# A change to a kernel

A Trainium2 kernel in Tile. Each change is traced through the code before it is run; then its result is given, and at the end why.

## The inputs

From the reference program:

~~~python
D_MODEL = 1024
BATCH = 1
SEQ = 1024
DEPTH = 1
DEC_BATCH = 1
DEC_SEQ = 512
PAST_LEN = 128
HEAD_DIM = 64
A_HEADS = D_MODEL // 128
A_KV_HEADS = 2
A_GROUP = A_HEADS // A_KV_HEADS
B_HEADS = D_MODEL // 128
D_FF = 4 * D_MODEL
GRID_W = 64
Q_BLOCK = 128
NA_WIN_ROWS = 8
NA_WIN_COLS = 16
ROPE_THETA = 10000.0
AXIS_ROPE_DIM = HEAD_DIM // 2
EPS = 1e-6
NEG_INF = -1e30
A_Q_W = A_HEADS * HEAD_DIM
A_KV_W = A_KV_HEADS * HEAD_DIM
B_W = B_HEADS * HEAD_DIM
W_IN_SPLITS = (A_Q_W, A_KV_W, A_KV_W, B_W, B_W, B_W, D_MODEL, D_MODEL)
W_IN_COLS = sum(W_IN_SPLITS)
kernel_name = "gated_gqa_axialrope_natten_encoder"
_drawn_inputs = setup_inputs
def setup_inputs(seed: int = 0) -> dict:
    key = jax.random.key(seed)
    ks = jax.random.split(key, 16)
    f32 = jnp.float32
    nrm = lambda k, shape, s: jax.random.normal(k, shape, f32) * s
    return {
        "x_prompt": nrm(ks[0], (BATCH, SEQ, D_MODEL), 1.0),
        "x_sample": nrm(ks[1], (DEC_BATCH, DEC_SEQ, D_MODEL), 1.0),
        "norm_mix_g": 1.0 + nrm(ks[2], (DEPTH, D_MODEL), 0.02),
        "w_in": nrm(ks[3], (DEPTH, D_MODEL, W_IN_COLS), D_MODEL ** -0.5),
        "a_q_norm_g": 1.0 + nrm(ks[4], (DEPTH, HEAD_DIM), 0.02),
        "a_k_norm_g": 1.0 + nrm(ks[5], (DEPTH, HEAD_DIM), 0.02),
        "b_rel_pos_bias": nrm(ks[6], (DEPTH, B_HEADS, 2 * NA_WIN_ROWS - 1, 2 * NA_WIN_COLS - 1), 0.1),
        "w_proj_a": nrm(ks[7], (DEPTH, A_Q_W, D_MODEL), A_Q_W ** -0.5),
        "w_proj_b": nrm(ks[8], (DEPTH, B_W, D_MODEL), B_W ** -0.5),
        "w_out": nrm(ks[9], (DEPTH, D_MODEL, D_MODEL), D_MODEL ** -0.5),
        "norm_mlp_g": 1.0 + nrm(ks[10], (DEPTH, D_MODEL), 0.02),
        "w_mlp_up": nrm(ks[11], (DEPTH, D_MODEL, D_FF), D_MODEL ** -0.5),
        "w_mlp_down": nrm(ks[12], (DEPTH, D_FF, D_MODEL), D_FF ** -0.5),
        "norm_final_g": 1.0 + nrm(ks[13], (D_MODEL,), 0.02),
    }
def setup_inputs(seed=0):
    import zlib
    import numpy as np
    out = dict(_drawn_inputs(seed))
    spreads = {}
    factors = {'norm_mix_g': 8.0,
     'a_q_norm_g': 8.0,
     'a_k_norm_g': 8.0,
     'b_rel_pos_bias': 6.806,
     'norm_mlp_g': 9.531,
     'norm_final_g': 7.466}
    for name, (base, spread) in spreads.items():
        noise = np.random.default_rng([zlib.crc32(name.encode()), seed]).standard_normal(out[name].shape)
        drawn = base * np.exp(spread * noise) if base else spread * noise
        out[name] = __import__('jax').numpy.asarray(drawn.astype(out[name].dtype))
    for name, factor in factors.items():
        out[name] = (out[name] * factor).astype(out[name].dtype)
    return out
~~~

## The kernel

This version passes the check below. Parts that the changes do not touch are left out, as marked.

~~~python
from contextlib import ExitStack
from functools import partial
import numpy as np
import concourse.bass as bass
import concourse.tile as tile
from concourse import mybir
from concourse.masks import make_identity
from concourse._compat import with_exitstack
F32 = mybir.dt.float32
F32R = mybir.dt.float32r
BF16 = mybir.dt.bfloat16
AF = mybir.ActivationFunctionType
ALU = mybir.AluOpType
AX = mybir.AxisListType
P = 128
D = 1024
NC8 = D // P
HD = 64
GRID_W = 64
# ... lines 20 to 28 left out
NTB = BT // P
# ... lines 30 to 48 left out
def encoder(ctx: ExitStack, tc: tile.TileContext, xs, outs, w):
    nc = tc.nc
    dram = ctx.enter_context(tc.tile_pool(name="dram", bufs=1, space=bass.MemoryType.DRAM))
    cst = ctx.enter_context(tc.tile_pool(name="cst", bufs=1))
    sml = ctx.enter_context(tc.tile_pool(name="sml", bufs=8))
# ... lines 54 to 60 left out
    sgp = mix.enter_context(tc.tile_pool(name="sgp", bufs=2))
    s8l = mix.enter_context(tc.tile_pool(name="s8l", bufs=NLEFT))
    pbig = mix.enter_context(tc.tile_pool(name="pbig", bufs=2, space=bass.MemoryType.PSUM))
    pmm = mix.enter_context(tc.tile_pool(name="pmm", bufs=4, space=bass.MemoryType.PSUM))
    hd = dram.tile([NTOK, D], F32, name="hd")
    hnd = dram.tile([NTOK, D], F32, name="hnd")
    def phase(name, bufs=2):
        return tc.tile_pool(name=name, bufs=bufs, reuse_waits="tile")
# ... lines 69 to 71 left out
        return slot(shape, dt, name, True)
    def mm(name):
        return pmm.tile([P, 512], F32, tag="mm", name=name)
    def big(name):
        return pbig.tile([P, 1024], F32, tag="big", name=name)
    ident = cst.tile([P, P], F32, name="ident")
    make_identity(nc, ident)
    gtab = cst.tile([P, 5, HD], F32, name="gtab")
    mhalf = cst.tile([P, 48], F32, name="mhalf")
    nc.vector.memset(mhalf, -0.5)
    shifted = dram.tile([16, 8, 24, 48], F32, name="shifted")
    biases = dram.tile([8, 16, 8, 16, 48], F32, name="biases")
    def row_bcast(dst, src, n, rep=1):
        return nc.sync.dma_start(dst, bass.AP(tensor=src.tensor, offset=src.offset, ap=[[0, P], [0, rep], [1, n]]))
    def setup_tables():
        gq = sgp.tile([P, 512], F32, tag="sg", name="gq", bufs=2)[:, 0:HD].rearrange("p (o d) -> p o d", o=1)
        tc.keep_in_program_order(row_bcast(gq, w["a_q_norm_g"], HD))
        tc.keep_in_program_order(row_bcast(gtab[:, 4:5, :], w["a_k_norm_g"], HD))
# ... lines 90 to 112 stand in the diff
        r = rstd(ss[:, 0:1], 1, D, nm, True)
        def spread():
            for q in range(2):
# ... lines 116 to 129 stand in the diff
            nc.tensor.transpose(pt[:, i % 8 * P : (i % 8 + 1) * P], ident, ident)
    pads = []
    def load_pad():
        pad = sgp.tile([P, 512], F32, tag="sg", name="pad", bufs=2)[0:24, :].rearrange("p (h c) -> p h c", h=8)
        pads.append(pad)
        nc.gpsimd.memset(pad, 0.0)
        nc.sync.dma_start(pad[4:19, :, 16:47], w["b_rel_pos_bias"][0].rearrange("h r c -> r h c"))
    def setup_bias():
        pad = pads.pop()
        for c in range(16):
            nc.sync.dma_start(shifted[c].rearrange("h r j -> r h j"), pad[:, :, 15 - c : 63 - c])
    def bias_row(r):
        nc.sync.dma_start(biases[r], shifted[:, :, 7 - r : 23 - r, :])
    def rstd(ss, n, width, name, pin=False):
        m = sml.tile([P, 8], F32, tag="ms", name=f"ms_{name}")
        op = nc.vector.tensor_scalar(m[:, :n], ss, 1.0 / width, EPS, op0=ALU.mult, op1=ALU.add)
        if pin:
            tc.keep_in_program_order(op)
        r = sml.tile([P, 8], F32, tag="rs", name=f"rs_{name}")
        nc.gpsimd.tensor_tensor(r[:, :n], m[:, :n], mhalf[:, :n], op=ALU.pow)
        return r
    def split(hi, lo, src, pin=False):
        op = nc.scalar.activation(hi, src, AF.Copy)
        if pin:
            tc.keep_in_program_order(op)
        n = src.shape[1]
        cut = [0, n // 2, n] if n % 2 == 0 else [0, n]
        for a, b in zip(cut, cut[1:]):
            op = nc.vector.tensor_tensor(lo[:, a:b], src[:, a:b], hi[:, a:b].bitcast(F32), op=ALU.subtract)
            if pin:
                tc.keep_in_program_order(op)
# ... lines 161 to 164 left out
    def warm_table(func, after, nm):
        d = sml.tile([P, 4], F32, tag="wt", name=f"wt{nm}", bufs=2)[:, 0:1]
        nc.scalar.activation(d, after, func)
    win = w["w_in"][0]
    def load_cols(src, off, ncol, name, alloc=None, pin=False, hold=None):
# ... lines 170 to 176 left out
        for k0 in range(0, nk, kp):
# ... lines 178 to 181 left out
            if pin:
                tc.keep_in_program_order(op)
# ... lines 184 to 193 left out
            cut = partial(split, hi[:, kk : kk + kn, :], lo[:, kk : kk + kn, :], rv, pin)
# ... lines 195 to 202 left out
    def flush(pin=False):
        while pending:
            op = pending.pop(0)()
            if pin:
                tc.keep_in_program_order(op)
    def norm_load(x, tt, pool, nm, bufs=2, pin=False):
        xt = pool.tile([P, D], F32, tag="xt", name=f"xt{nm}", bufs=bufs)
        op = nc.sync.dma_start(xt, x[tt * P : (tt + 1) * P, :])
        if pin:
            tc.keep_in_program_order(op)
        return xt
    def norm_tile(src, gb, pool, nm, tag="xn", bufs=2, pin=False, between=None):
        xn = pool.tile([P, D], F32, tag=tag, name=f"xn{nm}", bufs=bufs)
        ss = sml.tile([P, 8], F32, tag="ss", name=f"ss{nm}")
        op = nc.scalar.activation(xn, src, AF.Square, accum_out=ss[:, 0:1])
        if pin:
            tc.keep_in_program_order(op)
        r = rstd(ss[:, 0:1], 1, D, nm, pin)
        if between is not None:
            between()
        op = nc.vector.scalar_tensor_tensor(xn, src, r[:, 0:1], gb, op0=ALU.mult, op1=ALU.mult)
        if pin:
            tc.keep_in_program_order(op)
        return xn
    def norm_to(xn, src, gb, nm):
        ss = sml.tile([P, 8], F32, tag="ss", name=f"ss{nm}")
        nc.scalar.activation(xn, src, AF.Square, accum_out=ss[:, 0:1])
        r = rstd(ss[:, 0:1], 1, D, nm)
        nc.vector.scalar_tensor_tensor(xn, src, r[:, 0:1], gb, op0=ALU.mult, op1=ALU.mult)
        return xn
    def transpose_tile(xn, dest, j, nm, pin=False, between=()):
        pt = big(f"pt{nm}")
        for c in range(NC8):
            nc.tensor.transpose(pt[:, c * P : (c + 1) * P], xn[:, c * P : (c + 1) * P], ident)
        view = [
            (
                pt[:, q * 512 : (q + 1) * 512].rearrange("p (c t) -> p c t", t=P),
# ... lines 240 to 244 left out
        for src, hi, lo in view:
            op = nc.scalar.activation(hi, src, AF.Copy)
            if pin:
                tc.keep_in_program_order(op)
        for i, (src, hi, lo) in enumerate(view):
            for step in between[i : i + 1]:
                step()
            op = nc.vector.tensor_tensor(lo, src, hi.bitcast(F32), op=ALU.subtract)
            if pin:
                tc.keep_in_program_order(op)
# ... lines 255 to 265 left out
    def pair_t(nm, j, tiles, B, banks, tmp):
        b11, b21, b12, b22 = banks
        for halves, t in (((b11, b21), tiles[0]), ((b12, b22), tiles[1])):
            for c in range(NC8):
                nc.tensor.transpose(
                    halves[c // 4][:, (c % 4) * P : (c % 4 + 1) * P], t[:, c * P : (c + 1) * P], ident
                )
        cols = slice(j * P, (j + 1) * P)
        def v(t):
            return t.rearrange("p (k c) -> p k c", c=P)
        def hi(i, src):
            nc.scalar.activation(B[i][:, 0, :, cols], v(src), AF.Copy)
        def lo(i, src, eng=nc.vector):
# ... lines 279 to 282 left out
        nc.scalar.activation(y1, b12, AF.Copy)
# ... lines 284 to 300 left out
    class Trunk:
# ... lines 302 to 308 left out
        def p0(self, tt, pool, gb, xt=None, between=None):
            nm = f"{self.N}_{tt}"
            if xt is None:
                xt = norm_load(self.x, tt, pool, nm)
            return norm_tile(xt, gb, pool, nm, pin=self.t0 + tt in (1, 2), between=between)
        def stat(self, tt, pool, xt, pin=False, xn=None):
            nm = f"{self.N}_{tt}"
            if xn is None:
                xn = pool.tile([P, D], F32, tag="xn", name=f"xn{nm}", bufs=2)
            ss = sml.tile([P, 8], F32, tag="ss", name=f"ss{nm}")
            op = nc.scalar.activation(xn, xt, AF.Square, accum_out=ss[:, 0:1])
            if pin:
                tc.keep_in_program_order(op)
            return xn, xt, rstd(ss[:, 0:1], 1, D, nm, pin)
        def scale(self, st, gb):
            xn, xt, r = st
            op = nc.vector.scalar_tensor_tensor(xn, xt, r[:, 0:1], gb, op0=ALU.mult, op1=ALU.mult)
            tc.keep_in_program_order(op)
            return xn
        def p0_t(self, tt, xn, between=(), pin=False):
            tb, j = divmod(tt, 4)
            if tb not in self.xhl:
# ... lines 331 to 342 stand in the diff
                for src, (q, c), g in half:
                    tc.keep_in_program_order(
                        nc.vector.scalar_tensor_tensor(
                            lo[q][:, c, 0:P], src, g, hi[q][:, c, 0:P].bitcast(F32), op0=ALU.mult, op1=ALU.subtract
                        )
                    )
                if half[0][1] == (0, 0):
                    between()
            self.ready = 1
        def xh(self, tb, c):
            return self.xhl[tb][0][c // 4][:, c % 4, :]
        def xl(self, tb, c):
            return self.xhl[tb][1][c // 4][:, c % 4, :]
    def run(tr, nxt, first):
        N, x, T, NT, NB = tr.N, tr.x, tr.T, tr.NT, tr.NB
        xh, xl = tr.xh, tr.xl
        rows = T // GRID_W
        halves = rows // 8
        vd = dram.tile([T, 8, P], F32, name=f"vd{N}")
        zg = [dram.tile([D, T], F32, name=f"zg{N}_{i}") for i in range(2)]
# ... lines 363 to 365 left out
        def gate(goff, dst, c0=0, c1=NC8):
            nxt_w = load_cols(win, goff + c0 * P, P, f"g{N}_{goff}_{c0}")
            yield
            for c in range(c0, c1):
# ... lines 370 to 373 left out
                for tb in range(NB):
                    nm = f"{N}_{goff}_{c}_{tb}"
                    g_ = mm(f"gps{nm}")
                    for k in range(NC8):
                        mm3(g_, wg[k][0], wg[k][1], xh(tb, k), xl(tb, k), k == 0, k == NC8 - 1)
                        if k + 1 < NC8:
# ... lines 380 to 383 left out
                    sg = sgp.tile([P, 512], F32, tag="sg", name=f"sg{nm}", bufs=2)
                    nc.scalar.activation(sg, g_, AF.Tanh, scale=0.5)
                    nc.scalar.dma_start(dst[c * P : (c + 1) * P, tb * 512 : tb * 512 + 512], sg)
                    yield
        def finish_o(o, n, dst, pool, nm):
            t = pool.tile([HD, 512], F32, tag="ot", name=f"ot_{nm}", bufs=1)
            nc.scalar.activation(t[:, :n], o[HD:P, :n], AF.Copy)
# ... lines 391 to 393 left out
        def load_a(g):
            wh, wl, rq = [], [], []
            for kb in range(2):
                wh.append(slot([P, 4, 384], F32R, f"wgh{N}_{g}_{kb}"))
                wl.append(slot([P, 4, 384], F32R, f"wgl{N}_{g}_{kb}"))
                raw = rawp.tile([P, 1024], F32, tag="raw", name=f"rawq{N}_{g}_{kb}")
                rv = raw.rearrange("p (k c) -> p k c", c=256)
                nc.sync.dma_start(
                    rv,
                    win[kb * 512 : (kb + 1) * 512, 256 * g : 256 * g + 256].rearrange("(k p) c -> p k c", p=P),
                )
                rq.append(rv)
            for kb in range(2):
                split(wh[kb][:, :, 0:256], wl[kb][:, :, 0:256], rq[kb])
# ... lines 408 to 414 left out
            for kb in range(2):
                split(wh[kb][:, :, 256:384], wl[kb][:, :, 256:384], rv[:, kb * 4 : kb * 4 + 4, :])
            return wh, wl
        def load_v(g, alloc, pin=False, hold=None):
            return load_cols(win, 1792 + 256 * g, 256, f"v{N}_{g}", alloc, pin, hold)
        early = {}
        for g in range(2):
            with phase(f"phR{N}_{g}") as ph:
                xn_of = {}
                fresh = g == 0 and tr.ready < NT
                if fresh and not first:
                    xn_to = {
                        tr.ready + 1 - i: ph.tile([P, D], F32, tag=f"xn{i}", name=f"xn{N}_{tr.ready + 1 - i}", bufs=1)
                        for i in range(2)
                    }
                    xt = norm_load(x, tr.ready, ph, f"{N}_{tr.ready}")
                    xt1 = norm_load(x, tr.ready + 1, ph, f"{N}_{tr.ready + 1}")
                    room = [ph.tile([P, NC8, 256], F32R, tag="wv", name=f"wv{N}_{i}", bufs=2) for i in range(2)]
                    gb = ph.tile([P, 1, D], F32, tag="gb", name=f"gb{N}", bufs=1)
                    row_bcast(gb, w["norm_mix_g"], D)
# ... lines 435 to 443 stand in the diff
                    xt_of[tr.ready + 1] = xt1
                if first and fresh:
                    wh = [slot([P, 4, 384], F32R, f"wgh{N}_{g}_{kb}") for kb in range(2)]
                    wl = [slot([P, 4, 384], F32R, f"wgl{N}_{g}_{kb}") for kb in range(2)]
                    src = {}
                    def load_q(kb):
                        raw = rawp.tile([P, 1024], F32, tag="raw", name=f"rawq{N}_{g}_{kb}")
                        rv = raw.rearrange("p (k c) -> p k c", c=256)
                        tc.keep_in_program_order(
                            nc.sync.dma_start(
                                rv, win[kb * 512 : (kb + 1) * 512, 0:256].rearrange("(k p) c -> p k c", p=P)
                            )
                        )
                        src["q", kb] = rv, slice(0, 256)
                    load_q(0)
                    load_q(1)
                    x1 = norm_load(x, 1, ph, f"{N}_1", pin=True)
                    raw = rawp.tile([P, 1024], F32, tag="raw", name=f"rawkv{N}_{g}")
                    rv = raw.rearrange("p (k c) -> p k c", c=P)
                    for i, off in enumerate((512, 640)):
                        tc.keep_in_program_order(
                            nc.sync.dma_start(
                                rv[:, :, 64 * i : 64 * i + 64],
                                win[:, off : off + 64].rearrange("(k p) c -> p k c", p=P),
                            )
                        )
                    for kb in range(2):
                        src["kv", kb] = rv[:, kb * 4 : kb * 4 + 4, :], slice(256, 384)
                    x23 = slot([P, 2, D], F32, f"x23{N}", True)
# ... lines 473 to 481 stand in the diff
                            tc.keep_in_program_order(
                                eng.tensor_tensor(
                                    wl[kb][:, a, cs], s_[:, a], wh[kb][:, a, cs].bitcast(F32), op=ALU.subtract
                                )
                            )
# ... lines 487 to 498 stand in the diff
                    hi_of("kv", 1)
                    lo_of("kv", 1)
                    def second_tile():
                        tr.p0_t(1, xn_of.pop(1))
                        st = tr.stat(2, ph, xt_of[2], True)
                        gb_spread()
                        xn_of[2] = tr.scale(st, gb)
                        st_of[3] = tr.stat(3, ph, xt_of[3], True)
                        spread_tables()
                else:
                    wh, wl = early.pop("a") if early else load_a(g)
                if g == 0 and first:
                    spread_tables = setup_tables()
                if early:
                    wv = early.pop("v")
                elif fresh and not first:
                    wv = load_v(g, lambda s_, d_, n_: room.pop(0))
                else:
                    v_cut = [] if first and fresh else None
                    wv = load_v(g, lambda s_, d_, n_: ph.tile(s_, d_, tag="wv", name=n_, bufs=2), first and fresh, v_cut)
# ... lines 519 to 522 left out
                r0 = tr.ready
# ... lines 524 to 527 left out
                def heads_t(tt):
                    nm = f"{N}_{g}_{tt}"
                    pt = big(f"pq{nm}")[:, :384].rearrange("p (b q) -> p b q", q=P)
                    rrf = rr_of.pop(tt).rearrange("p h d -> p (h d)")
                    for b in range(3):
                        nc.tensor.transpose(pt[:, b, :], rrf[:, b * P : (b + 1) * P], ident)
                    ts_ = slice(tt * P, (tt + 1) * P)
                    half = (slice(0, HD), slice(HD, P))
                    nc.scalar.activation(kT[:, 0, ts_], pt[:, 2, :], AF.Copy)
                    for e in range(2):
                        nc.scalar.activation(qT[e][half[e], :, ts_], pt[half[e], 0:2, :], AF.Copy)
                    nc.vector.tensor_tensor(kT[:, 1, ts_], pt[:, 2, :], kT[:, 0, ts_].bitcast(F32), op=ALU.subtract)
                    for e in range(2):
                        nc.vector.tensor_tensor(
                            qT[e][half[1 - e], :, ts_],
                            pt[half[e], 0:2, :],
# ... lines 544 to 546 left out
                def values(tt):
                    tb, j = divmod(tt, 4)
                    nm = f"{N}_{g}_{tt}"
                    js = slice(j * P, (j + 1) * P)
                    zv = mm(f"zv{nm}")[:, :256]
                    for k in range(NC8):
                        mm3(zv, xh(tb, k)[:, js], xl(tb, k)[:, js], wv[k][0], wv[k][1], k == 0, k == NC8 - 1)
                    vt = ph.tile([P, 4, P], F32R, tag="vt", name=f"vt{nm}", bufs=2)
                    zv4 = zv.rearrange("p (h d) -> p h d", d=HD)
                    nc.scalar.activation(vt[:, :, 0:HD], zv4, AF.Copy)
# ... lines 557 to 561 left out
                for tt in range(NT):
                    tb, j = divmod(tt, 4)
                    nm = f"{N}_{g}_{tt}"
                    def next_tile():
                        tr.p0_t(tt + 1, xn_of.pop(tt + 1))
                        if first and tt == 1:
                            xn_of[3] = tr.scale(st_of.pop(3), gb)
                        flush_heads()
                    to_come = fresh and first and tt > 0 and tr.ready <= tt + 1 < NT
                    in_z = first and to_come and tt > 0
                    if to_come and not in_z:
                        next_tile()
                    if fresh and not first and r0 + 2 <= tt + 4 < NT:
                        xt_of[tt + 4] = norm_load(x, tt + 4, ph, f"{N}_{tt + 4}")
                    rt = ph.tile([P, 2, HD], F32, tag="rt", name=f"rt{nm}", bufs=3)
                    op = nc.sync.dma_start(rt, w["rope"][tt * P : (tt + 1) * P])
                    if first and fresh and tt < 2:
                        tc.keep_in_program_order(op)
                    z = mm(f"z{nm}")[:, :384]
                    js = slice(j * P, (j + 1) * P)
# ... lines 582 to 587 stand in the diff
                            xl(tb, k)[:, js],
                            wh[k // 4][:, k % 4, cs],
                            wl[k // 4][:, k % 4, cs],
                            k == 0,
                            k == NC8 - 1,
                        )
                        if opening and (cs.start, k) == (256, 0):
                            second_tile()
                        if first and fresh and (tt, k) in ((1, 2), (2, 0)):
                            v_cut.pop(0)()
                        if in_z and k == (5 if tt == 1 else 2):
                            next_tile()
                    if tt >= 2:
                        values(tt - 2)
                        heads_t(tt - 2)
                    sq = ph.tile([P, 5, HD], F32, tag="sq", name=f"sq{nm}", bufs=1)
                    zq = z[:, :320].rearrange("p (h d) -> p h d", d=HD)
                    ss = sml.tile([P, 8], F32, tag="ss", name=f"ssA{nm}")
# ... lines 606 to 609 left out
                    if ahead_:
                        for t_ in list(xn_of):
                            tr.p0_t(t_, xn_of.pop(t_), pin=True)
                        for t_ in list(st_of):
                            xn_of[t_] = tr.scale(st_of.pop(t_), gb)
                    def rotate(tt, nm, z, zq, r, rt, pin):
                        t = ph.tile([P, 5, HD], F32, tag="t", name=f"t{nm}", bufs=2)
                        for i in range(5):
                            op = nc.vector.scalar_tensor_tensor(
                                t[:, i, :], zq[:, i, :], r[:, i : i + 1], gtab[:, i, :], op0=ALU.mult, op1=ALU.mult
                            )
                            if pin:
                                tc.keep_in_program_order(op)
                        nc.scalar.activation(vhl[:, tt, 0:HD], z[:, 320:384], AF.Copy)
# ... lines 624 to 630 left out
                        for e in range(2):
                            nc.gpsimd.tensor_tensor(
                                u4[:, :, :, e],
                                t4[:, :, :, 1 - e],
                                S4[:, :, :, e].to_broadcast([P, 5, HD // 2]),
                                op=ALU.mult,
                            )
                        nc.vector.tensor_tensor(t, t, rt[:, 0:1, :].to_broadcast([P, 5, HD]), op=ALU.mult)
# ... lines 639 to 642 left out
                    heads.append(partial(rotate, tt, nm, z, zq, r, rt, first and fresh and tt < 2 or ahead_))
# ... lines 644 to 646 left out
                    if fresh and not first and t_ < NT:
                        xn = xn_to.pop(t_, None)
                        if xn is None:
                            xn = ph.tile([P, D], F32, tag=f"xn{5 - t_ & 1}", name=f"xn{N}_{t_}", bufs=1)
                        st_of[t_] = tr.stat(t_, ph, xt_of.pop(t_), xn=xn)
# ... lines 652 to 666 left out
            with phase(f"phA{N}_{g}") as ph:
                units = [(h, qb) for h in range(4) for qb in range(NB)]
                PP = {}
                def s_tile(u, j):
# ... lines 671 to 675 left out
                    for kb in range(NB):
                        ks = slice(kb * 512, kb * 512 + 512)
                        nc.tensor.matmul(s[:, ks], lhs, kT[:, 0, ks], start=True, stop=False)
                        nc.tensor.matmul(s[:, ks], lhs, kT[:, 1, ks], start=False, stop=True)
                    nm_ = sml.tile([P, 1], F32, tag="nm", name=f"nm{nm}")
                    nc.vector.tensor_reduce(nm_, s, axis=AX.X, op=ALU.max, negate=True)
                    p = ph.tile([P, T], F32, tag="P", name=f"p{nm}", bufs=8)
                    l = sml.tile([P, 1], F32, tag="l", name=f"l{nm}")
                    nc.scalar.activation(p, s, AF.Exp, bias=nm_, accum_out=l)
                    rl = sml.tile([P, 1], F32, tag="rl", name=f"rl{nm}")
                    nc.vector.reciprocal(rl, l)
                    nc.gpsimd.tensor_scalar(p, p, rl, 1.0, op0=ALU.mult, op1=ALU.mult)
                    PP[u, j] = p
                o_of = {}
                def pv(u, kc, hi, lo):
                    h, qb = u
                    if kc == 0:
                        o_of[u] = mm(f"o{N}_{g}_{h}_{qb}")
# ... lines 694 to 704 left out
                for ui, u in enumerate(units):
# ... lines 706 to 714 left out
                    for kc in range(NT):
                        pt = mm(f"pT{N}_{g}_{h}_{qb}_{kc}")
                        for j in range(4):
                            nc.tensor.transpose(
                                pt[:, j * P : (j + 1) * P], PP[u, j][:, kc * P : (kc + 1) * P], ident
# ... lines 720 to 722 left out
                        nc.scalar.activation(hi, pt, AF.Copy)
                        nc.vector.tensor_tensor(lo, pt, hi.bitcast(F32), op=ALU.subtract)
# ... lines 725 to 738 left out
        def load_o(br, hold=None):
            parts = []
            for k in range(4 - br):
# ... lines 742 to 744 left out
                if br == 0:
                    cut = partial(split, t[:, 0, :], t[:, 1, :], raw[:, :T])
                else:
                    hl = [t[:, i, :].rearrange("p (r j c) -> p r j c", j=4, c=16) for i in range(2)]
                    cut = partial(split, hl[0], hl[1], raw[:, :T].rearrange("p (j r c) -> p r j c", j=4, c=16))
# ... lines 750 to 755 left out
        def proj_a(pool, hold):
            nxt_w = load_cols(w["w_proj_a"][0], 0, P, f"pa{N}_0", slot_left)
            oA = load_o(0, hold)
            yield
            for c in range(NC8):
                wp = nxt_w
                if c + 1 < NC8:
                    nxt_w = load_cols(w["w_proj_a"][0], (c + 1) * P, P, f"pa{N}_{c + 1}", slot_left)
                else:
                    wp_b.append(load_cols(w["w_proj_b"][0], 0, P, f"pb{N}_0"))
                for tb in range(NB):
                    if c % 4 == 0:
                        mA[tb, c // 4] = slot([P, 4, 512], F32, f"mA{N}_{tb}_{c}", True)
                    p_ = mm(f"ppa{N}_{c}_{tb}")
                    cs = slice(tb * 512, tb * 512 + 512)
                    za = pool.tile([P, 512], F32, tag="za", name=f"za{N}_{c}_{tb}", bufs=2)
                    nc.sync.dma_start(za, zg[0][c * P : (c + 1) * P, cs])
                    for k in range(4):
                        mm3(p_, wp[k][0], wp[k][1], oA[k][:, 0, cs], oA[k][:, 1, cs], k == 0, k == 3)
                        if k < 3:
                            yield
                    nc.vector.scalar_tensor_tensor(
                        mA[tb, c // 4][:, c % 4, :], za, 1.0, p_, op0=ALU.add, op1=ALU.mult
# ... lines 779 to 784 left out
        with phase(f"phB{N}") as ph:
# ... lines 786 to 806 left out
            def qkproj(pr, wqk, dest):
# ... lines 808 to 811 left out
                for tb in range(NB):
                    cs = slice(tb * 512, tb * 512 + 512)
                    pq = mm(f"pqb{N}_{pr}_{tb}")
                    for k in range(NC8):
                        mm3(pq, wq[k][0], wq[k][1], xh(tb, k), xl(tb, k), k == 0, k == NC8 - 1)
                        yield
                    for e in range(2):
                        hs = slice(64 * e, 64 * e + 64)
                        ls = slice(64 - 64 * e, 128 - 64 * e)
                        src = pq[hs].rearrange("p (r j c) -> p j r c", j=4, c=16)
                        def strip_view(s_):
                            return qT[s_, e, :].rearrange("p (j r c) -> p j r c", j=4, c=16)[
# ... lines 824 to 826 left out
                        nc.scalar.activation(dst_h, src, AF.Copy, scale=0.125)
                        for jj in range(4):
                            nc.vector.scalar_tensor_tensor(
# ... lines 830 to 833 left out
                                op0=ALU.mult,
                                op1=ALU.subtract,
                            )
                    pk = mm(f"pkb{N}_{pr}_{tb}")
                    for k in range(NC8):
                        mm3(pk, wk[k][0], wk[k][1], xh(tb, k), xl(tb, k), k == 0, k == NC8 - 1)
                        yield
                    for e in range(2):
                        hs = slice(64 * e, 64 * e + 64)
                        ls = slice(64 - 64 * e, 128 - 64 * e)
                        for os_ in (hs, ls):
                            nc.scalar.activation(kT[e][os_, 0, cs], pk[hs], AF.Copy)
                        for os_ in (hs, ls):
                            nc.vector.tensor_tensor(
                                kT[e][os_, 1, cs], pk[hs], kT[e][hs, 0, cs].bitcast(F32), op=ALU.subtract
# ... lines 849 to 852 left out
            def s_unit(u):
                h, js = u
                s = big(f"sb{N}_{h}_{js[0]}")
                p = ph.tile([P, 2, nkey], F32, tag="pb", name=f"pb{N}_{h}_{js[0]}", bufs=2)
                nm_, l, rl = (
                    sml.tile([P, 8], F32, tag=n_, name=f"{n_}b{N}_{h}_{js[0]}") for n_ in ("ms", "ss", "rs")
                )
                for x, (j, hf) in enumerate((j, hf) for j in js for hf in range(halves)):
# ... lines 861 to 892 left out
                    nc.gpsimd.tensor_scalar(p[:, x], p[:, x], rl[:, x : x + 1], 1.0, op0=ALU.mult, op1=ALU.mult)
                PT[u] = p
            def t_unit(u):
                h, js = u
                nm = f"{N}_{h}_{js[0]}"
                p = PT[u]
                if halves == 2:
                    hl = ph.tile([P, 4, 2, 2, P], F32R, tag="bh", name=f"bh{nm}", bufs=2)
                    todo = [(hf, mm(f"ptb{nm}_{hf}")[:, : nkc * P], slice(hf, hf + nkc), hf) for hf in range(2)]
                else:
                    hl = ph.tile([P, 4, 2, 1, P], F32R, tag="bh", name=f"bh{nm}", bufs=2)
                    pt = mm(f"ptb{nm}")
                    todo = [(0, pt, slice(0, 4), 0)]
                    for x in range(4):
                        nc.tensor.transpose(
                            pt[:, x * P : (x + 1) * P], p[:, x // 2, x % 2 * P : (x % 2 + 1) * P], ident
                        )
                for x, pt, ks, hf in todo:
                    if halves == 2:
                        for i in range(nkc):
                            nc.tensor.transpose(pt[:, i * P : (i + 1) * P], p[:, x, i * P : (i + 1) * P], ident)
                    src = pt.rearrange("p (k q) -> p k q", q=P)
                    dh, dl = hl[:, ks, 0, hf, :], hl[:, ks, 1, hf, :]
                    nc.scalar.activation(dh, src, AF.Copy)
                    nc.vector.tensor_tensor(dl, src, dh.bitcast(F32), op=ALU.subtract)
                PT[u] = hl
            def v_unit(u):
                h, js = u
                nm = f"{N}_{h}_{js[0]}"
                hl = PT.pop(u)
                o = mm(f"ob{nm}")
                if halves == 2:
                    ov = o.rearrange("p (i h q) -> p i h q", i=2, h=2)
                    seq = [
                        (ov[:, :, a:b, :], kc, js[0], hl[:, kc, :, a:b, :], n == 0, n == 3)
                        for n, (kc, a, b) in enumerate([(1, 0, 2), (2, 0, 2), (0, 0, 1), (3, 1, 2)])
                    ]
                else:
                    ov = o.rearrange("p (x i q) -> p x i q", x=2, i=2)
                    seq = [
                        (ov[:, x], kc, j, hl[:, 2 * x + kc, :, 0, :], kc == 0, kc == 1)
                        for x, j in enumerate(js)
                        for kc in range(2)
                    ]
                for dst, kc, j, part, first_, last_ in seq:
                    nc.tensor.matmul(
                        dst, strips[h][:, j, kc, :], part, start=first_, stop=last_, skip_group_check=True
                    )
                ps = slice(64 * (h % 2), 64 * (h % 2) + 64) if h >= 6 else slice(0, 64)
                t = ph.tile([HD, 512], F32, tag="ot", name=f"ot_B{nm}", bufs=1)
                nc.scalar.activation(t, o[HD:P], AF.Copy)
                b = ph.tile([P, 512], F32, tag="os", name=f"os_B{nm}", bufs=2)[ps]
                nc.vector.tensor_tensor(b, o[0:HD], t, op=ALU.add)
                if halves == 2:
                    b0, b1 = b[:, 0:256], b[:, 256:512]
                    def place(t_):
                        return t_[:, js[0] * 256 : js[0] * 256 + 256]
                else:
                    bv = b.rearrange("p (x i q) -> p x i q", x=2, i=2)
                    b0, b1 = bv[:, :, 0, :], bv[:, :, 1, :]
                    def place(t_):
                        v = t_.rearrange("p (j q) -> p j q", q=P)
                        return v[:, 1:3] if js[0] == 1 else v[:, 0:4:3]
# ... lines 956 to 961 left out
                def token(t_):
                    v = t_.rearrange("p (r j c) -> p j r c", j=4, c=16)
                    return v[:, js[0]] if halves == 2 else v[:, 1:3] if js[0] == 1 else v[:, 0:4:3]
                hi, lo = (token(oX3[0][ps, i, :]) for i in range(2))
                b0 = b0.rearrange("p (r c) -> p r c" if halves == 2 else "p x (r c) -> p x r c", c=16)
                nc.scalar.activation(hi, b0, AF.Copy)
# ... lines 968 to 975 left out
            units = [(h, js) for h in range(8) for js in groups]
# ... lines 977 to 981 left out
            for i in range(n + LS + LV):
# ... lines 983 to 986 left out
                if i < n:
# ... lines 988 to 990 left out
                    if i % per == (6 if JN == 1 else 2) and i + 2 < n:
# ... lines 992 to 994 left out
                        for _ in range(NC8):
# ... lines 996 to 1013 left out
                if qp is not None and NB == 2:
                    for _ in range(NC8):
# ... lines 1016 to 1021 left out
        with phase(f"phG{N}") as ph:
# ... lines 1023 to 1028 left out
            def hn_raw(j, between=None):
                res = []
                for t in (j, j + 3):
# ... lines 1032 to 1034 left out
                    if between:
                        between.pop(0)()
                return res
            xr_of = {}
            def rows_late(tt):
                xr = ph.tile([P, D], F32, tag="k4", name=f"xr{N}_1_{tt}", bufs=4)[:, 0:512]
                op = nc.sync.dma_start(xr, x[tt * P : (tt + 1) * P, 512:1024])
                if tt == NT - 1:
                    tc.keep_in_program_order(op)
# ... lines 1044 to 1051 left out
            for c in range(NC8):
                wp = wp_b.pop(0)
                for c_ in {0: (1, 2), NC8 - 2: (), NC8 - 1: ()}.get(c, (c + 2,)):
                    wp_b.append(load_cols(w["w_proj_b"][0], c_ * P, P, f"pb{N}_{c_}", pool_wp))
                zs_of, pp_of = {}, {}
                for tb in range(NB):
# ... lines 1058 to 1064 left out
                    pp_of[tb] = mm(f"ppb{nm}")
# ... lines 1066 to 1068 left out
                for tb, k in todo:
                    mv = [oX[k][:, i, tb * 512 : tb * 512 + 512] for i in range(2)]
                    mm3(pp_of[tb], wp[k][0], wp[k][1], mv[0], mv[1], k == 0, k == 3)
                    if k < 3:
                        continue
                    sg, p_ = zs_of[tb], pp_of[tb]
                    nc.vector.scalar_tensor_tensor(sg, sg, 1.0, p_, op0=ALU.add, op1=ALU.mult)
                    nc.vector.tensor_tensor(sg, sg, mA[tb, c // 4][:, c % 4, :], op=ALU.add)
                    hi, lo = (mgs[tb, c // 4][i][:, c % 4, :] for i in range(2))
                    nc.scalar.activation(hi, sg, AF.Copy, scale=0.5)
                    nc.vector.scalar_tensor_tensor(lo, sg, 0.5, hi.bitcast(F32), op0=ALU.mult, op1=ALU.subtract)
                if c == 5:
                    wos[0] = load_cols(w["w_out"][0], 0, 512, f"o{N}_0", pool_wo)
            hs_ = {i: slot([P, 2, D], F32, f"h{N}_{i}") for i in range(2)}
            gb = ph.tile([P, 1, D], F32, tag="gb", name=f"gbm{N}", bufs=1)
            row_bcast(gb, w["norm_mlp_g"], D)
            gb = gb[:, 0]
            gn = None
            if nxt is not None:
                gn = ph.tile([P, 1, D], F32, tag="gn", name=f"gn{N}", bufs=1)
                row_bcast(gn, w["norm_mix_g"], D)
                gn = gn[:, 0]
            ahead, xa = [], {}
            for half in range(2):
                wo = wos[half]
                hc = slice(half * 512, half * 512 + 512)
                for tt in range(NT):
                    tb, j = divmod(tt, 4)
                    nm = f"{N}_{half}_{tt}"
                    r0 = tr.t0 + tt * P
                    rows_ = slice(r0, r0 + P)
# ... lines 1100 to 1108 left out
                    if ht is None and half == 1 and not later:
                        ht = ph.tile([P, D], F32, tag="k4", name=f"ht{nm}", bufs=4)
                        nc.sync.dma_start(ht[:, 0:512], hd[rows_, 0:512])
                    if half == 1 and nxt is not None and tt == 0:
                        for t_ in (0, 1, 2, 3):
                            if t_ < 2:
                                xa[t_] = ph.tile([P, D], F32, tag="k4", name=f"xa{N}_{t_}", bufs=4)
                            else:
                                xa[t_] = rawp.tile([P, D], F32, tag="raw", name=f"xa{N}_{t_}")
                            nc.sync.dma_start(xa[t_], nxt.x[t_ * P : (t_ + 1) * P, :])
                        ahead.append((0, norm_tile(xa[0], gn, ph, f"n{N}_0", "k4", 4)))
                    if half == 0 and NB == 1:
# ... lines 1121 to 1123 left out
                        todo = [(k, i) for k in range(NC8) for i in range(4)] if tt == 0 else []
                        o = o4[tt]
                    else:
                        o = mm(f"op{nm}")
                        o4 = {j: o}
                        todo = [(k, j) for k in range(NC8)]
                    for k, i in todo:
                        js = slice(i * P, (i + 1) * P)
                        mm3(
                            o4[i],
                            mgs[tb, k // 4][0][:, k % 4, js],
                            mgs[tb, k // 4][1][:, k % 4, js],
# ... lines 1136 to 1138 left out
                            k == NC8 - 1,
# ... lines 1140 to 1144 left out
                    if ht is not None:
                        op = nc.vector.tensor_tensor(ht[:, hc], o, xr, op=ALU.add)
                        if half == 1 and nxt is not None:
                            tc.keep_in_program_order(op)
                        if nxt is None:
                            (nc.scalar if half == 1 else nc.gpsimd).dma_start(hd[rows_, hc], ht[:, hc])
                        elif half == 1:
                            st = slice(0, D) if tb == 0 else hc
# ... lines 1153 to 1158 left out
                    if half == 1:
                        if later:
                            late_norms.append(r0)
                        else:
                            hn = norm_tile(ht, gb, ph, f"h{nm}", "k4", 4)
                            nc.gpsimd.dma_start(hnd[rows_, :], hn)
                        if nxt is None:
                            if tt == 2:
                                hn_t = hn_raw(0)
                            if tt == 3:
                                right.close()
                                open_bb()
                                a11 = sgp.tile([P, 4, P], F32, tag="sg", name="a11", bufs=2)
# ... lines 1172 to 1174 left out
                            if 3 <= tt <= 5:
                                j = tt - 3
                                if j == 2:
                                    a0 = first_a0.pop().tile([P, 2, 4, P], F32R, name="A0_0_0")
                                    nc.scalar.activation(a0[:, 0], a11, AF.Copy)
# ... lines 1180 to 1189 left out
    def mlp():
        ms = ctx.enter_context(ExitStack())
        rw = ms.enter_context(phase("rw", 6))
        bb = bbs[0]
        k4 = ms.enter_context(phase("k4", 16))
        k2 = ms.enter_context(phase("k2", 14))
        ps = ms.enter_context(tc.tile_pool(name="ps", bufs=8, space=bass.MemoryType.PSUM, reuse_waits="tile"))
# ... lines 1197 to 1204 left out
        def raw4(name):
            return rw.tile([P, D], F32, tag="rw", name=name)
        def cut(hi, lo, src):
            nc.scalar.activation(hi, src, AF.Copy)
# ... lines 1209 to 1222 left out
        def up_dma(st):
            res = []
            for i in range(2):
                if st == (0, 0) and i == 1:
                    gl.append(rw.tile([P, 1, D], F32, tag="rw", name="gbl"))
# ... lines 1228 to 1413 left out
        def spread(steps, n):
# ... lines 1415 to 1451 left out
        def late_norm(r0):
            xn = raw_k4(f"xnl{r0}")
# ... lines 1454 to 1522 left out
        def final_half(t):
            h = hs[t // 3][:, t % 3, 512:1024]
            y = raw4(f"y{t}")
            s_ = edge_t[:, 3 * (t - NTB) : 3 * (t - NTB) + 3]
# ... lines 1527 to 1530 left out
        def final_rest(t, width):
            s_ = early[t]
# ... lines 1533 to 1542 left out
        def final_last(o, e, t, before):
            s_ = early[t]
# ... lines 1545 to 1567 left out
        def final_scale(t, h, y, width):
            s_ = early[t]
            dst = outs[1][(t - 4) * P : (t - 3) * P, :]
            def left(c0):
                cs = slice(c0, c0 + width)
# ... lines 1573 to 1649 left out
    for i, tr in enumerate(trunks):
# ... lines 1651 to 1665 left out
def _mask_table(rows):
# ... lines 1667 to 1670 left out
    for hf in range(halves):
        for ct, j in enumerate((0, 1, 3)):
            c0 = (0, 8, 24, 32)[j]
            for p in range(P):
                r, c = hf * 8 + p // 16, 16 * j + p % 16
                rs = min(max(r - wr // 2, 0), rows - wr) - (4 if hf else 0)
                cs = min(max(c - 8, 0), GRID_W - 16) - c0
# ... lines 1678 to 1704 left out
~~~

## The check

Each version is built for the chip and then run in the instruction-level simulator with its race detector on. The run must end, and the outputs must be finite and agree with the reference within bounds. A version can fail by a data race, a semaphore race, a deadlock, NaN or inf, wrong values, a read of memory that it has not written, or a refusal by the build. The simulator fills memory that was never written with NaN and refuses most reads of bytes that still belong to an earlier tile. Tile gives a tile its slot at its first write; tiles of one tag take their slots in the order in which the code first writes them, while other ready work may be reordered; a deadlock over slots is found when the kernel is built.

## Change 1, to the kernel above

~~~diff
--- before.py
+++ after.py
@@ -90,23 +90,32 @@
         return lambda: tc.keep_in_program_order(
             nc.vector.tensor_scalar(gtab[:, 0:4, :], gq.to_broadcast([P, 4, HD]), 0.125, None, op0=ALU.mult)
         )
-    def ask_row(src, pool):
-        row = pool.tile([P, D], F32, tag="xn", name="grow", bufs=2)[0:1, :]
-        nc.scalar.dma_start(row, bass.AP(tensor=src.tensor, offset=src.offset, ap=[[0, 1], [1, D]]))
+    def ask_row(src):
         g8 = sgp.tile([P, 512], F32, tag="sg", name="g8", bufs=2)[0:NC8, 0:P]
         nc.scalar.dma_start(g8, bass.AP(tensor=src.tensor, offset=src.offset, ap=[[P, NC8], [1, P]]))
-        ones = sgp.tile([P, 512], F32, tag="sg", name="ones", bufs=2)[0:1, 0:P]
+        ones = sgp.tile([P, 512], F32, tag="sg", name="ones", bufs=2)[:, 0:P]
         tc.keep_in_program_order(nc.vector.memset(ones, 1.0))
-        return row, g8, ones
-    def first_norm(xt, gb, row, g8, ones, pool, nm):
+        return g8, ones
+    def first_norm(xt, gb, g8, ones, pool, nm):
         warm_up(6)
         pt = big("grow")
-        for q in range(2):
-            qs = slice(q * 512, q * 512 + 512)
-            nc.tensor.matmul(pt[:, qs], ones, row[:, qs], start=True, stop=True)
         pg = mm("g8")[:, 0:NC8]
         tc.keep_in_program_order(nc.tensor.transpose(pg, g8, ident[0:NC8, 0:NC8]))
+        warm_up(22)
         gcol = sml.tile([P, 8], F32, tag="ms", name="gcol")
+        tc.keep_in_program_order(nc.vector.tensor_scalar(gcol, pg, 1.0, None, op0=ALU.mult))
+        for q in range(2):
+            tc.keep_in_program_order(
+                nc.vector.tensor_tensor(
+                    gb[:, q * 512 : q * 512 + 512].rearrange("p (k c) -> p k c", c=P),
+                    ident.rearrange("p (o c) -> p o c", o=1).to_broadcast([P, 4, P]),
+                    gcol[:, q * 4 : q * 4 + 4].rearrange("p (k o) -> p k o", o=1).to_broadcast([P, 4, P]),
+                    op=ALU.mult,
+                )
+            )
+        def grow(q):
+            qs = slice(q * 512, q * 512 + 512)
+            tc.keep_in_program_order(nc.tensor.matmul(pt[:, qs], ones, gb[:, qs], start=True, stop=True))
         xn = pool.tile([P, D], F32, tag="xn", name=f"xn{nm}", bufs=2)
         ss = sml.tile([P, 8], F32, tag="ss", name=f"ss{nm}")
         tc.keep_in_program_order(nc.scalar.activation(xn, xt, AF.Square, accum_out=ss[:, 0:1]))
@@ -116,14 +125,13 @@
                 qs = slice(q * 512, q * 512 + 512)
                 tc.keep_in_program_order(nc.scalar.activation(gb[:, qs], pt[:, qs], AF.Copy))
         def rest():
-            for q in range(2):
-                qs = slice(q * 512, q * 512 + 512)
-                tc.keep_in_program_order(
-                    nc.vector.tensor_scalar(xn[:, qs], xt[:, qs], r[:, 0:1], None, op0=ALU.mult)
-                )
-            tc.keep_in_program_order(nc.vector.tensor_scalar(gcol, pg, 1.0, None, op0=ALU.mult))
+            l, h = slice(0, 512), slice(512, 1024)
+            tc.keep_in_program_order(nc.vector.tensor_scalar(xn[:, l], xt[:, l], r[:, 0:1], None, op0=ALU.mult))
+            tc.keep_in_program_order(
+                nc.gpsimd.tensor_scalar(xn[:, h], xt[:, h], r[:, 0:1], 1.0, op0=ALU.mult, op1=ALU.mult)
+            )
             return xn, gcol
-        return rest, spread, pt
+        return rest, spread, pt, grow
     def warm_up(n):
         pt = big("warm")
         for i in range(n):
@@ -331,12 +339,13 @@
                 self.xhl[tb] = new_hl(f"x{self.N}_{tb}", (True, self.NB == 1 or tb == 1))
             transpose_tile(xn, self.xhl[tb], j, f"x{self.N}_{tt}", pin or self.t0 + tt < 4, between)
             self.ready = tt + 1
-        def p0_first(self, xn, gcol, between):
+        def p0_first(self, xn, gcol, between, then):
             hi, lo = self.xhl[0] = new_hl(f"x{self.N}_0", (True, self.NB == 1))
             pts = [mm(f"ptx{self.N}_0_{q}") for q in range(2)]
             part = [(pts[c // 4][:, c % 4 * P : (c % 4 + 1) * P], (c // 4, c % 4), gcol[:, c : c + 1]) for c in range(NC8)]
             for c, (src, at, g) in enumerate(part):
                 tc.keep_in_program_order(nc.tensor.transpose(src, xn[:, c * P : (c + 1) * P], ident))
+            then()
             for half in (part[:4], part[4:]):
                 for src, (q, c), g in half:
                     tc.keep_in_program_order(nc.scalar.activation(hi[q][:, c, 0:P], src, AF.Copy, scale=g))
@@ -435,9 +444,9 @@
                     gb = gb[:, 0]
                 elif fresh:
                     gb = ph.tile([P, D], F32, tag="gb", name=f"gb{N}", bufs=1)
-                    row, g8, ones = ask_row(w["norm_mix_g"], ph)
+                    g8, ones = ask_row(w["norm_mix_g"])
                     xt = norm_load(x, tr.ready, ph, f"{N}_{tr.ready}")
-                    norm_rest, gb_spread, gb_ps = first_norm(xt, gb, row, g8, ones, ph, f"{N}_0")
+                    norm_rest, gb_spread, gb_ps, grow = first_norm(xt, gb, g8, ones, ph, f"{N}_0")
                 xt_of, st_of = {}, {}
                 if fresh and not first:
                     xt_of[tr.ready] = xt
@@ -473,9 +482,9 @@
                     for i in range(2):
                         tc.keep_in_program_order(nc.sync.dma_start(x23[:, i, :], x[(2 + i) * P : (3 + i) * P, :]))
                         xt_of[2 + i] = x23[:, i, :]
-                    def hi_of(part, kb):
+                    def hi_of(part, kb, a=slice(0, 4)):
                         s_, cs = src[part, kb]
-                        tc.keep_in_program_order(nc.scalar.activation(wh[kb][:, :, cs], s_, AF.Copy))
+                        tc.keep_in_program_order(nc.scalar.activation(wh[kb][:, a, cs], s_[:, a], AF.Copy))
                     def lo_of(part, kb, eng=nc.vector):
                         s_, cs = src[part, kb]
                         for a in (slice(0, 2), slice(2, 4)):
@@ -487,12 +496,13 @@
                     hi_of("q", 0)
                     xn, gcol = norm_rest()
                     lo_of("q", 0)
-                    hi_of("q", 1)
                     st1 = []
                     def amid():
+                        for a in (slice(0, 2), slice(2, 4)):
+                            hi_of("q", 1, a)
                         lo_of("q", 1)
                         st1.append(tr.stat(1, ph, x1, True))
-                    tr.p0_first(xn, gcol, amid)
+                    tr.p0_first(xn, gcol, amid, partial(grow, 0))
                     xn_of[1] = tr.scale(st1.pop(), gb_ps)
                     hi_of("kv", 0)
                     lo_of("kv", 0, nc.gpsimd)
@@ -582,6 +592,13 @@
                     opening = first and g + tt == 0
                     pieces = (slice(0, 256), slice(256, 384)) if opening else (slice(0, 384),)
                     for cs, k in [(cs, k) for cs in pieces for k in range(NC8)]:
+                        if opening and (cs.start, k) == (0, 0):
+                            hx, hw = xh(tb, k)[:, js], wh[0][:, 0, cs]
+                            nc.tensor.matmul(z[:, cs], hx, hw, start=True, stop=False)
+                            nc.tensor.matmul(z[:, cs], hx, wl[0][:, 0, cs], start=False, stop=False)
+                            grow(1)
+                            nc.tensor.matmul(z[:, cs], xl(tb, k)[:, js], hw, start=False, stop=False)
+                            continue
                         mm3(
                             z[:, cs],
                             xh(tb, k)[:, js],
~~~

### Trace

1. The diff, hunk by hunk.
   - `ask_row`: `row` (tag "xn") is gone; `ones` grows from one partition to `[:, 0:P]`, tag "sg".
   - `first_norm`: the two matmuls from `row` go. `warm_up(22)` is added and `gcol` is copied from `pg` early. `gb` is filled from `ident` times `gcol`, and a closure `grow(q)` writes `pt[:, qs]`, one PSUM bank per q.
   - `rest`: the high half of `xn` moves to gpsimd; `grow` joins the return values.
   - `p0_first`: a `then()` call follows the eight transposes.
   - The caller passes `partial(grow, 0)`; `hi_of("q", 1)` moves into `amid`, cut in two.
   - z loop: the opening (0, 0) step is written out by hand, with `grow(1)` between its second and third matmul.

2. Does the new `gb` give the right row? `g8` is [8, 128], and its transpose `pg` is [128, 8] with pg[p, k] = g[128k + p]. The vector op writes gb[p, k, c] = ident[p, c] * gcol[p, k], for k = 0..3 when q = 0 and 4..7 when q = 1. A [128, 128] all-ones stationary operand sums over p, so pt[m, 128k + c] = g[128k + c] on every output partition m. Each output column has one nonzero term. First block, k = 0: columns 0..127 receive g[0..127]. Last, k = 7: columns 896..1023. The values are right once both halves are written.

3. Operand legality. `ident`, `gcol` and `gb` are in SBUF and the multiply is on Vector. `pg` is one PSUM input of a `tensor_scalar`, and the Trainium skill (PSUM) allows Vector one PSUM tensor input. The gpsimd `tensor_scalar` uses `xn`, `xt` and `r`, all SBUF, so the rule that GpSimd has no PSUM access is kept. Each matmul output is 512 fp32 columns, exactly one 2 KiB bank. Legal.

4. Can the split of `xn` leave the transposes with half a tile? `rest` writes columns 0..511 on Vector and 512..1023 on gpsimd, both traced before `p0_first`. Transposes c = 0..3 read the first half, c = 4..7 the second; Tile tracks both writes. The Square that wrote `xn` earlier precedes both through the tile dependency and through `r`. It closes.

5. Does moving `hi_of("q", 1)` leave a read first? `amid` runs the two halves a = 0:2 and 2:4 before `lo_of("q", 1)`, which reads `wh[1]`. The pieces cover all four k blocks over columns 0..255. The z loop reads `wh[1]` at k = 4 at the earliest, after `p0_first` has been traced. It closes.

6. The handwritten z step: hx·hw with start=True, hx·wl, then xl·hw, all on `z[:, 0:256]`. `grow(1)` writes a bank of `pt`, a different tile, so its start flag clears bits in another bank only. `continue` skips `mm3` for this k alone; the conditions after it name (256, 0), (1, 2), (2, 0) and `in_z`, none of which holds at tt = 0, k = 0. The accumulation is sound.

7. Who writes and reads `pt`, in traced order? `pt = big("grow")` is [P, 1024], tag "big", two slots.
   - `warm_up(6)` first writes its own big tile, columns 0..767.
   - `warm_up(22)` first writes a second big tile, all eight blocks.
   - `pt` has its first write at `grow(0)`, called by `then()` in `p0_first`: columns 0..511. With two slots it lands on the one a warm tile had, most simply the first.
   - `grow(1)` is the only writer of columns 512..1023, since the removed loop over `row` was the former writer of both.

8. Is every read of the second half after `grow(1)`? `gb_spread()` runs in `second_tile`, at (256, 0), later than the (0, 0) step holding `grow(1)`. That reader is ordered correctly. The other reader is `xn_of[1] = tr.scale(st1.pop(), gb_ps)`, right after `tr.p0_first(xn, gcol, amid, partial(grow, 0))`. The returned tuple ends `pt, grow`, so `gb_ps` is `pt`. `scale` is `nc.vector.scalar_tensor_tensor(xn, xt, r[:, 0:1], gb, ...)` over all 1024 columns, with no slice.

9. Could `grow(1)` be traced before that `scale`? Its only call is under `if opening and (cs.start, k) == (0, 0)` inside `for tt in range(NT)`. That loop comes after the whole `if first and fresh` block, after `setup_tables()` and after `load_v`. So the order is: `grow(0)`, `scale` reading columns 0..1023, and later `grow(1)`. Dependencies are taken in traced order, so `scale` waits for `grow(0)` only, and `grow(1)` becomes a write that must follow the read. No schedule can reverse it.

10. What do those columns hold at the read? Nothing under the name `pt` has written 512..1023. The slot was last owned by a warm tile: with `warm_up(6)`, columns 512..767 carry identity blocks and 768..1023 nothing from it. So 2 KiB per partition of the operand is another tile's bytes or unwritten ones. The access is refused before a wrong `xn` for tile 1 could flow on to an output.

11. Does a cycle come first at the build? `scale` needs `grow(0)`, `x1`, `r`; `grow(0)` needs `gb`, `ones` and a free big slot, released by a warm tile with no later readers. `grow(1)` needs `scale` done, which does not need z. `second_tile` takes the other big slot for its transposes. `ones` now stays until `grow(1)`, but `g8` frees its "sg" slot after the transpose for `gq`. The printed lines show no cycle; the position of `load_pad()` among the left-out lines is not printed.

12. Weighing: the algebra, the handwritten accumulation and the engine moves hold. The certain fault is the `scale` of tile 1 reading the second bank of `pt` before its only writer. It occurs on every schedule, early in the run, and the forecast is a refused read of unwritten or foreign bytes.

Verdict before the run: it reads memory that it has not written, or goes out of bounds (chance of passing: 4 in 100).

### Result

The version read memory that it had not written, or went out of bounds.

~~~text
RuntimeError: Attempt to read data for psum tensor grow_120 (id: 2) accessed memory that's potentially conflicting with
  - warm_113 (line 76, id: 1)
~~~

## Trying a fix

Steps 8 to 10 found this fault. The refused PSUM operand grow_120 is `pt`, passed as `gb_ps`; warm_113, line 76, is an earlier tile of tag "big". The full-width `scale` must follow `grow(1)`. Deferring it to `second_tile` keeps both matmul placements.

~~~diff
--- before.py
+++ after.py
@@ -504,5 +504,4 @@
                         st1.append(tr.stat(1, ph, x1, True))
                     tr.p0_first(xn, gcol, amid, partial(grow, 0))
-                    xn_of[1] = tr.scale(st1.pop(), gb_ps)
                     hi_of("kv", 0)
                     lo_of("kv", 0, nc.gpsimd)
@@ -510,5 +509,5 @@
                     lo_of("kv", 1)
                     def second_tile():
-                        tr.p0_t(1, xn_of.pop(1))
+                        tr.p0_t(1, tr.scale(st1.pop(), gb_ps))
                         st = tr.stat(2, ph, xt_of[2], True)
                         gb_spread()
~~~

At (256, 0) both `grow(0)` and `grow(1)` have been traced, so `scale` waits for writers of all 1024 columns; the z matmuls before it need only tile 0. The extra lifetime of `x1`, its statistics and `xn` ends before `stat(2)` asks for another "xn" slot, and the kv splits need none of them. The remaining risk is a left-out line that expects `xn_of[1]` earlier, or a later fault that the refusal hid; neither seems likely. Chance of passing: 85 in 100.

The patched version passed the check.

The passing run bears out the deferral: `scale` now follows both `grow` calls, and no fault hidden behind the first showed in the simulator; the patched version was not run on a chip. The patch cures the fault and keeps both matmul placements. It gives up tile 1's scaling ahead of the kv splits and the first z matmuls. Calling `grow(1)` just before the old `scale` line would be another place to mend. The forecast guessed at left-out lines that might use `xn_of[1]`.

## Why change 1 failed

Tile takes dependencies in the order in which the code is written, so a read waits only for writers that stand before it; this rests on the code's order and on the simulator's refusal of another tile's bytes. Before the change, the loop over `row` in `first_norm` wrote both halves of `pt` ahead of every reader.

A chip would be harmed too (not run): the code multiplies tile 1 of the first sequence it processes by whatever the bank holds in place of the gain for columns 512 to 1023.

The trace in hindsight. Steps 8 and 9 decided it and hold. The result confirms step 7's expectation that `pt` took a warm tile's slot. The names `warm_113` and `grow_120` fit the first warm-up, since the code makes the tile of `warm_up(6)` before `pt` and that of `warm_up(22)` after it; this is inferred from the numbers in the names. Step 10's block count holds: six transposes of 128 columns reach column 767. Step 11 rested in part on left-out lines, the place of `load_pad()`, and the failing run's reaching a read in the simulator settles that no cycle stopped the build. The patched version passed with the handwritten accumulation of step 6 and the engine moves of step 4 in place.

To carry over. When a tile's fill is split into deferred calls, find the first read of each part in program order, including reads through a returned alias such as `gb_ps`, and check that the call filling that part stands before it.
